# A change to a kernel

A Trainium2 kernel in raw Bass. Each change is traced through the code before it is run; then its result is given, and at the end why.

## The inputs

From the reference program:

~~~python
D_MODEL = 1024
BATCH = 1
SEQ = 256
DEPTH = 2
PLE_DIM = 256
EPS = 1e-6
N_ATTN_HEADS = 8
N_BUCKETS = 32
MAX_DISTANCE = 128
SC_WIDTH = D_MODEL // 2
CONV_WIDTH = 3
SWA_HEADS = N_ATTN_HEADS
SWA_KV_HEADS = 2
SWA_HEAD_DIM = (D_MODEL // 2) // SWA_HEADS
SWA_WINDOW = 128
SWA_BLOCK = 128
SWA_Q_WIDTH = SWA_HEADS * SWA_HEAD_DIM
SWA_KV_WIDTH = SWA_KV_HEADS * SWA_HEAD_DIM
D_IN_EVEN = 3 * SC_WIDTH + SWA_Q_WIDTH + 2 * SWA_KV_WIDTH
MOBA_HEADS = N_ATTN_HEADS
MOBA_HEAD_DIM = D_MODEL // MOBA_HEADS
MOBA_BLOCK = 256
MOBA_TOPK = 3
MOBA_Q_CHUNK = 32
D_FF = ((8 * D_MODEL // 3 + 127) // 128) * 128
N_EXPERTS = 8
TOP_K = 2
D_FF_EXPERT = 7 * D_MODEL // 2
N_EVEN = (DEPTH + 1) // 2
N_ODD = DEPTH // 2
kernel_name = "hybrid_conv_swa_moba_moe_trunk"
_drawn_inputs = setup_inputs
def setup_inputs(seed: int = 0) -> dict:
    key = jax.random.key(seed)
    ks = iter(jax.random.split(key, 40))
    f32 = jnp.float32
    def dense(shape, fan_in):
        return jax.random.normal(next(ks), shape, f32) * (fan_in ** -0.5)
    def gain(shape):
        return 1.0 + 0.05 * jax.random.normal(next(ks), shape, f32)
    return {
        "x": jax.random.normal(next(ks), (BATCH, SEQ, D_MODEL), f32),
        "p": jax.random.normal(next(ks), (DEPTH, BATCH, SEQ, PLE_DIM), f32),
        "rel_bias": 0.5 * jax.random.normal(next(ks), (N_BUCKETS, N_ATTN_HEADS), f32),
        "final_norm": gain((D_MODEL,)),
        "e_norm_mix": gain((N_EVEN, D_MODEL)),
        "e_w_in": dense((N_EVEN, D_MODEL, D_IN_EVEN), D_MODEL),
        "e_conv_w": dense((N_EVEN, CONV_WIDTH, SC_WIDTH), CONV_WIDTH),
        "e_sinks": 0.5 * jax.random.normal(next(ks), (N_EVEN, SWA_HEADS), f32),
        "e_w_out": dense((N_EVEN, SC_WIDTH + SWA_Q_WIDTH, D_MODEL), SC_WIDTH + SWA_Q_WIDTH),
        "e_norm_ffn": gain((N_EVEN, D_MODEL)),
        "e_ffn_gate": dense((N_EVEN, D_MODEL, D_FF), D_MODEL),
        "e_ffn_up": dense((N_EVEN, D_MODEL, D_FF), D_MODEL),
        "e_ffn_down": dense((N_EVEN, D_FF, D_MODEL), D_FF),
        "e_norm_ple": gain((N_EVEN, D_MODEL)),
        "e_ple_gate": dense((N_EVEN, D_MODEL, D_MODEL), D_MODEL),
        "e_ple_proj": dense((N_EVEN, PLE_DIM, D_MODEL), PLE_DIM),
        "o_norm_mix": gain((N_ODD, D_MODEL)),
        "o_w_qkv": dense((N_ODD, D_MODEL, 3 * D_MODEL), D_MODEL),
        "o_w_o": dense((N_ODD, D_MODEL, D_MODEL), D_MODEL),
        "o_norm_ffn": gain((N_ODD, D_MODEL)),
        "o_router": dense((N_ODD, D_MODEL, N_EXPERTS), D_MODEL),
        "o_exp_gate": dense((N_ODD, N_EXPERTS, D_MODEL, D_FF_EXPERT), D_MODEL),
        "o_exp_up": dense((N_ODD, N_EXPERTS, D_MODEL, D_FF_EXPERT), D_MODEL),
        "o_exp_down": dense((N_ODD, N_EXPERTS, D_FF_EXPERT, D_MODEL), D_FF_EXPERT),
        "o_norm_ple": gain((N_ODD, D_MODEL)),
        "o_ple_gate": dense((N_ODD, D_MODEL, D_MODEL), D_MODEL),
        "o_ple_proj": dense((N_ODD, PLE_DIM, D_MODEL), PLE_DIM),
    }
def setup_inputs(seed=0):
    import zlib
    import numpy as np
    out = dict(_drawn_inputs(seed))
    spreads = {}
    factors = {'e_sinks': 4.742, 'o_norm_ple': 66.872, 'e_norm_ple': 3.262, 'o_norm_mix': 2.96}
    for name, (base, spread) in spreads.items():
        noise = np.random.default_rng([zlib.crc32(name.encode()), seed]).standard_normal(out[name].shape)
        drawn = base * np.exp(spread * noise) if base else spread * noise
        out[name] = jnp.asarray(drawn.astype(out[name].dtype))
    for name, factor in factors.items():
        out[name] = (out[name] * factor).astype(out[name].dtype)
    return out
~~~

## The kernel

This version passes the check below. Parts that the changes do not touch are left out, as marked.

~~~python
from contextlib import ExitStack
import numpy as np
import concourse.bass as bass
from concourse import mybir
F32 = mybir.dt.float32
F32R = mybir.dt.float32r
I32 = mybir.dt.int32
ALU = mybir.AluOpType
ACT = mybir.ActivationFunctionType
AX = mybir.AxisListType.X
P = 128
SEQ, D, HEADS, BUCKETS, PLE = 256, 1024, 8, 32, 256
TT = SEQ // P
KC = D // P
EPS = 1e-6
HALF = 512
# ... lines 17 to 25 left out
EXTRA = 3
JOBS = EXPERTS + EXTRA
TILE = 2048
RAW, SPLIT = 6, 3
Q0_T, KV_T, CONV_T = 0, 2, 3
# ... lines 31 to 33 left out
QKV_T = PLE0_T + 5
OUT1_T = QKV_T + 3 * HEADS // 2
# ... lines 36 to 58 left out
    for layer, reach in ((0, SWA_WINDOW), (1, SEQ)):
# ... lines 60 to 64 left out
def trunk(nc, x, p, rel_bias, final_norm, e_norm_mix, e_w_in, e_conv_w, e_sinks, e_w_out,
# ... lines 66 to 71 left out
    with ExitStack() as ctx:
        def sb(name, shape, dt=F32):
            return ctx.enter_context(nc.sbuf_tensor(name, shape, dt))
        def sem(name):
            return ctx.enter_context(nc.semaphore(name))
# ... lines 77 to 80 left out
        xn = sb("xn", [P, TT, D])
# ... lines 82 to 97 left out
        ssq = sb("ssq", [P, 4, TT])
        rstd = sb("rstd", [P, TT])
# ... lines 100 to 110 left out
        v0 = work[:, D + SEQ:D + 2 * SEQ].rearrange("p (t n) -> p t n", t=TT)
# ... lines 112 to 120 left out
        sig = work[:, 2 * D:4 * D].rearrange("p (b n) -> p b n", b=4)
        y_sb = work[:, 2 * D:3 * D]
        pick = work[:, 3 * D:3 * D + 2 * P].rearrange("p (t s) -> p t s", t=TT)
        pick_g = work[:, 3 * D + 2 * P:3 * D + 4 * P].rearrange("p (t s) -> p t s", t=TT)
        place = work[:, 3 * D + 4 * P:3 * D + 6 * P]
        route = work[:, 4 * D:5 * D]
# ... lines 127 to 133 left out
        table_probe = sb("table_probe", [1, 5])
        ident = cst[:, C_IDENT:C_IDENT + P]
        iota = cst[:, C_IOTA:C_IOTA + P]
        bank = [ctx.enter_context(nc.psum_tensor(f"bank{i}", [P, HALF], F32)) for i in range(8)]
        tile_loaded = [sem(f"tile_loaded{i}") for i in range(RAW)]
        hi_made, lo_made, tile_used = sem("hi_made"), sem("lo_made"), sem("tile_used")
        x_loaded, cst_loaded = sem("x_loaded"), sem("cst_loaded")
        diag_in_loaded, aux_loaded = sem("diag_in_loaded"), sem("aux_loaded")
        first_gain_loaded = sem("first_gain_loaded")
        gain_loaded = [sem("gain_loaded0"), sem("gain_loaded1")]
        diag_ready, diag_copied = sem("diag_ready"), sem("diag_copied")
        diag_stored = [sem("diag_stored0"), sem("diag_stored1")]
        bias_loaded = [sem("bias_loaded0"), sem("bias_loaded1")]
        taps_ready, taps_made = sem("taps_ready"), sem("taps_made")
        pT_ready, p_hi_made, p_lo_made = sem("pT_ready"), sem("p_hi_made"), sem("p_lo_made")
        r_hi_made, r_lo_made = sem("r_hi_made"), sem("r_lo_made")
        memsets_done = sem("memsets_done")
        h_ready, squares_made, xn_ready = sem("h_ready"), sem("squares_made"), sem("xn_ready")
        xT_ready, x_hi_made, x_lo_made = sem("xT_ready"), sem("x_hi_made"), sem("x_lo_made")
        vec_step = sem("vec_step")
        q0_made, kv0_made, c_made, b_made = sem("q0_made"), sem("kv0_made"), sem("c_made"), sem("b_made")
        conv_hi_made, conv_lo_made, conv_made = sem("conv_hi_made"), sem("conv_lo_made"), sem("conv_made")
        qkv1_made = sem("qkv1_made")
        scores_ready, negmax_ready, exp_made = sem("scores_ready"), sem("negmax_ready"), sem("exp_made")
        probs_ready, probT_ready, probT_made = sem("probs_ready"), sem("probT_ready"), sem("probT_made")
        oT_ready, oT_hi_made, oT_lo_made = sem("oT_ready"), sem("oT_hi_made"), sem("oT_lo_made")
        silu_made, hid_made = sem("silu_made"), sem("hid_made")
        hid_hi_made, hid_lo_made = sem("hid_hi_made"), sem("hid_lo_made")
        gated_made = sem("gated_made")
        sig_made, proj_made = sem("sig_made"), sem("proj_made")
        logits_ready, route_exp_ready, route_exp_made = sem("logits_ready"), sem("route_exp_ready"), sem("route_exp_made")
        chosen_ready, ranks_ready, jobs_ready = sem("chosen_ready"), sem("ranks_ready"), sem("jobs_ready")
        pick_made, gather_ready, xg_hi_made, xg_lo_made = sem("pick_made"), sem("gather_ready"), sem("xg_hi_made"), sem("xg_lo_made")
        job_read = sem("job_read")
        pickT_ready, place_made = sem("pickT_ready"), sem("place_made")
        e_silu_made, e_hid_made = sem("e_silu_made"), sem("e_hid_made")
        hidT_ready, hidT_hi_made, hidT_lo_made = sem("hidT_ready"), sem("hidT_hi_made"), sem("hidT_lo_made")
        y_made, scatter_ready, scatter_added = sem("y_made"), sem("scatter_ready"), sem("scatter_added")
        out_stored = sem("out_stored")
        sum_ready = sem("sum_ready")
# ... lines 174 to 200 left out
        def norm_groups(i):
            first = 0 if i == 3 else 4
            return [(g, half, t, bank[first + g]) for g, (half, t) in enumerate(QUARTERS)]
        def wait_sum(eng, done, b, n):
            eng.wait_ge(*((tile_used, n + 1) if b == 3 else (sum_ready, 3 * done + b + 1)))
        @block.sync
        def _(sp):
            def load(n, src, slot=None):
                if slot is not None or n >= RAW:
                    sp.wait_ge(lo_made, n - RAW + 1)
                slot = n % RAW if slot is None else slot
                sp.dma_start(raw[:, slot].rearrange("p (c n) -> p c n", c=src.shape[1]), src)\
                  .then_inc(tile_loaded[slot], 16)
            def cols_of(w, c0, n, k0=0, k=KC):
                return w[k0 * P:(k0 + k) * P, c0:c0 + n].rearrange("(c p) n -> p c n", p=P)
            def rows_of(w, pair):
                return w[pair * 2 * P:(pair + 1) * 2 * P, :].rearrange("(c p) n -> p c n", p=P)
            for t in range(TT):
                sp.dma_start(h[:, t], x[0, t * P:(t + 1) * P, :]).then_inc(x_loaded, 16)
            w_in = e_w_in[0]
            for i in range(2):
                load(Q0_T + i, cols_of(w_in, 3 * SC, HALF, 4 * i, 4))
            load(KV_T, cols_of(w_in, 4 * SC, 2 * P))
            sp.wait_ge(diag_stored[0], 16)
            for i in range(2):
                for part, first in enumerate((SC, 2 * SC, 0)):
                    load(CONV_T + 3 * i + part, cols_of(w_in, first + i * 2 * P, 2 * P))
# ... lines 228 to 234 left out
            with sp.Fori(0, (PAIRS - 1) // 2) as r:
# ... lines 236 to 252 left out
            def expert(j, e):
# ... lines 254 to 257 left out
                with sp.Fori(1, BLOCKS) as b:
# ... lines 259 to 264 left out
            with sp.Fori(0, EXPERTS) as j:
                expert(j, j)
            nj = job_count(sp)
            with sp.If(nj > EXPERTS):
                with sp.Fori(EXPERTS, nj) as j:
# ... lines 270 to 279 stand in the diff
                pool.dma_start(gain[:, i % 2], bass.AP(tensor=gains[i].tensor, offset=gains[i].offset, ap=[[0, P], [1, D]]))\
                    .then_inc(gain_loaded[i % 2], 16)
            pool.dma_start(oh, onehots).then_inc(diag_in_loaded, 16)
# ... lines 283 to 291 left out
            def store_diagonals(layer):
                pool.dma_start(diag_dram[layer], diag[:, layer * DIAGS:(layer + 1) * DIAGS].unsqueeze(1)
                               .broadcast_to((HEADS, P, DIAGS))).then_inc(diag_stored[layer], 16)
            def load_bias(layer):
                pool.wait_ge(diag_stored[layer], 16)
                for first, col, n in ((P, 0, P), (0, P, 2 * P)):
                    pool.dma_start(bias[:, :, col:col + n],
                                   bass.AP(tensor=diag_dram.tensor, offset=layer * HEADS * P * DIAGS + P - 1 + first,
                                           ap=[[DIAGS - 1, P], [P * DIAGS, HEADS], [1, n]])).then_inc(bias_loaded[layer], 16)
# ... lines 301 to 305 left out
            for i in range(2, 7):
                pool.wait_ge(xn_ready, 4 * (i - 1))
                load_gain(i)
        @block.scalar
        def _(act):
            act.dma_start(gain[:, 0], bass.AP(tensor=gains[0].tensor, offset=gains[0].offset, ap=[[0, P], [1, D]]))\
               .then_inc(first_gain_loaded, 16)
            act.dma_start(cst[:, :], consts).then_inc(cst_loaded, 16)
            def split(n, slot=None, rounds=None):
                slot = n % RAW if slot is None else slot
                rounds = n // RAW if rounds is None else rounds
                act.wait_ge(tile_loaded[slot], 16 * rounds + 16)
                act.activation(w_hi[:, slot % SPLIT], raw[:, slot], ACT.Copy).then_inc(hi_made, 1)
            def load_table(use, function):
                act.activation(table_probe[:, use:use + 1], cst[0:1, 0:1], function)
            def step(n, slot=None, rounds=None):
                act.wait_ge(tile_used, n + 1)
# ... lines 323 to 330 stand in the diff
                for g, half, t, b in norm_groups(i):
                    act.wait_ge(xT_ready, 4 * i + g + 1)
                    act.activation(x_hi[:, 4 * half:4 * half + 4, t * P:(t + 1) * P],
                                   b[:, :].rearrange("p (c t) -> p c t", c=4), ACT.Copy).then_inc(x_hi_made, 1)
            def attention(layer, lead, extra):
                first = layer * HEADS
                def exponentials(hd):
                    a = first + hd
                    s, st = score[:, a % 2], stat[:, a % 2]
                    act.wait_ge(negmax_ready, a + 1)
                    act.activation(s[:, 0:P], s[:, 0:P], ACT.Exp, bias=st[:, 1, 0:1], accum_out=st[:, 2, 0:1])
                    if layer == 0:
                        act.activation(st[:, 3, :], st[:, 1, :], ACT.Exp, bias=sink[:, hd:hd + 1])
                    act.activation(s[:, P:DIAGS], s[:, P:DIAGS], ACT.Exp, bias=st[:, 1, 1:2],
                                   accum_out=st[:, 2, 1:2]).then_inc(exp_made, 1)
                def output(hd):
                    act.wait_ge(oT_ready, first + hd + 1)
                    dst, src = head_out(layer, hd, m_hi)
                    act.activation(dst, src, ACT.Copy).then_inc(oT_hi_made, 1)
                exponentials(0)
                exponentials(1)
                lead()
                for hd in range(HEADS):
                    extra(hd)
                    if hd:
                        output(hd - 1)
                    act.wait_ge(probT_ready, first + hd + 1)
                    act.activation(probT[:, hd % 2], bank[6][:, 0:DIAGS], ACT.Copy).then_inc(probT_made, 1)
                    if hd + 2 < HEADS:
                        exponentials(hd + 2)
                output(HEADS - 1)
            def split_q():
                for n in range(2):
                    act.wait_ge(tile_loaded[n], 16)
                    for dst, src in zip(by_group(w_hi[:, n], True), by_group(raw[:, n], False)):
                        ins = act.activation(dst, src, ACT.Copy)
                    ins.then_inc(hi_made, 1)
            norm(0, split_q)
            split(KV_T)
            for l in range(2):
# ... lines 371 to 382 stand in the diff
                act.wait_ge(pT_ready, l + 1)
                act.activation(p_hi[:, l], bank[6 + l][:, :].rearrange("p (c t) -> p c t", c=2), ACT.Copy).then_inc(p_hi_made, 1)
            act.activation(r_hi[:, :, :], r_raw[:, :, :], ACT.Copy).then_inc(r_hi_made, 1)
            def beside(hd):
                if hd < 4:
                    conv_tile(hd + 2)
                elif hd % 2:
                    step(OUT0_T + hd // 2 - 2)
            def conv_tile(hd):
                step(CONV_T + hd)
                i, part = hd // 3, hd % 3
                if part == 0:
                    if i:
                        act.wait_ge(conv_made, 1)
                    act.activation(c_sb, bank[(3 * i) % 4][:, :].rearrange("p (j t) -> p j t", j=2), ACT.Copy).then_inc(c_made, 1)
                if part == 2:
                    act.wait_ge(conv_made, i + 1)
                    act.activation(m_hi[:, 2 * i:2 * i + 2], conv_a, ACT.Copy).then_inc(conv_hi_made, 1)
# ... lines 401 to 416 left out
            with act.Fori(0, (PAIRS - 1) // 2) as r:
                for u in range(2):
                    n = FFN_T + 2 + 3 * u
                    ffn_up(n + 6 * r, 1 + u + 2 * r, 1 - u, n % RAW, (rounds(n) + r, rounds(n + 1) + r))
                    step(n + 2 + 6 * r, (n + 2) % RAW, rounds(n + 2) + r)
            def sigmoids(done, n):
                for b in range(4):
                    wait_sum(act, done, b, n)
                    act.activation(sig[:, b], bank[4 + b][:, :], ACT.Sigmoid).then_inc(sig_made, 1)
            norm(2, lambda: step(PLE0_T - 1))
            for i in range(3):
                step(PLE0_T + i)
            load_table(1, ACT.Sigmoid)
            sigmoids(2, PLE0_T + 4)
            norm(3, lambda: step(PLE0_T + 3))
# ... lines 432 to 444 stand in the diff
                if hd >= HEADS - 2:
                    step(OUT1_T + hd - HEADS + 2)
            qkv_tile(0)
            qkv_tile(1)
            attention(1, lambda: qkv_tile(2), beside1)
            step(OUT1_T + 2)
            norm(4, lambda: step(OUT1_T + 3))
# ... lines 452 to 456 left out
            step(PROJ1_T)
            for b in range(4):
                act.activation(proj1[:, b], bank[b][:, :], ACT.Copy).then_inc(proj_made, 1)
            def gathered(j):
                act.wait_ge(gather_ready, j + 1)
                for half in range(2):
                    act.activation(x_hi[:, 4 * half:4 * half + 4, 0:P],
                                   bank[4 + half][:, :].rearrange("p (c t) -> p c t", c=4), ACT.Copy).then_inc(xg_hi_made, 1)
            def expert(j):
# ... lines 466 to 496 left out
                for half in range(2):
                    act.activation(y_sb[:, half * HALF:(half + 1) * HALF], bank[6 + half][:, :], ACT.Copy).then_inc(y_made, 1)
# ... lines 499 to 508 left out
        def _(pe):
# ... lines 510 to 518 left out
            XHL, MHL = (x_hi, x_lo), (m_hi, m_lo)
# ... lines 520 to 540 left out
            def down_tile(n, a, c0, b0, start, stop, slot=None, last=False, norm=None, chunks=(0, 1)):
                wait_tile(n)
                w = w_tile(n if slot is None else slot, D)
                for b in range(4):
                    t, half = b // 2, b % 2
                    if norm is not None and b in (0, 2):
                        wait_chunks(norm, 2 * b)
                    for kk in chunks:
                        three(bank[b0 + b][:, :], both(a, ALL, c0 + kk, slice(t * P, (t + 1) * P)),
                              both(w, ALL, kk, slice(half * HALF, (half + 1) * HALF)),
                              start and kk == 0, stop and kk == 1,
                              None if kk == 0 else tile_used if b == 3 else sum_ready if last else None)
            def norm(i):
                for g, half, t, b in norm_groups(i):
                    pe.wait_ge(xn_ready, 4 * i + g + 1)
                    for c in range(4):
# ... lines 557 to 563 stand in the diff
                    if hd >= 2:
                        pe.wait_ge(negmax_ready, a - 1)
                    if layer == 1:
                        pe.wait_ge(qkv1_made, 3 * (hd // 2) + 2)
                    q, k = qT_of(hd), kT_of(hd)
                    pe.matmul(b[:, 0:P], q[:, 0:P], k[:, 0:P], start=True, stop=True)
                    pe.matmul(b[:, P:DIAGS], q[:, P:SEQ], k, start=True, stop=True).then_inc(scores_ready, 1)
                def output(hd):
                    a = layer * HEADS + hd
                    if layer == 1:
                        pe.wait_ge(qkv1_made, 3 * (hd // 2) + 3)
                    pe.wait_ge(probT_made, a + 1)
                    if hd:
                        pe.wait_ge(oT_lo_made, a)
                    o = head_out(layer, hd, m_hi)[1]
                    v, pT = v_of(hd), probT[:, hd % 2]
                    pe.matmul(o[:, 0:P], v[0], pT[:, 0:P], start=True, stop=True)
                    pe.matmul(o[:, P:SEQ], v[0], pT[:, P:2 * P], start=True, stop=False)
                    pe.matmul(o[:, P:SEQ], v[1], pT[:, 2 * P:DIAGS], start=False, stop=True).then_inc(oT_ready, 1)
                scores(0)
                scores(1)
                lead()
                for hd in range(HEADS):
                    a = layer * HEADS + hd
                    extra(hd)
                    if hd:
                        output(hd - 1)
                    pe.wait_ge(probs_ready, a + 1)
                    for c in range(3):
                        mm = pe.transpose(bank[6][:, c * P:(c + 1) * P], score[:, a % 2, c * P:(c + 1) * P], ident)
# ... lines 594 to 600 stand in the diff
            for l in range(2):
                pe.matmul(bank[2 + l][0:HEADS, 0:DIAGS], rel[:, :], oh[:, l * DIAGS:(l + 1) * DIAGS],
                          start=True, stop=True).then_inc(diag_ready, 1)
            for i in range(2):
                wait_chunks(0, 4 * i)
                wait_tile(Q0_T + i)
                w = w_tile(Q0_T + i, HALF)
                for j in range(4):
                    if j == 2:
                        pe.wait_ge(diag_copied, 2)
                    for k in range(4):
                        three(bank[j][:, 0:SEQ], both(w, ALL, k, slice(j * P, (j + 1) * P)), both(XHL, ALL, 4 * i + k), (i, k) == (0, 0), (i, k) == (1, 3),
                              tile_used if (j, k) == (3, 3) else None)
            wait_tile(KV_T)
            w = w_tile(KV_T, 2 * P)
            for k in range(KC):
                three(bank[4][:, 0:SEQ], both(w, ALL, k, slice(0, P)), both(XHL, ALL, k), k == 0, k == KC - 1)
            token_tile(KV_T, 5, P, P, tile_used)
            def group(hd):
                return slice(SWA_D * (hd // 4), SWA_D * (hd // 4) + SWA_D)
            def out_tile(i, chunks=(0, 1)):
# ... lines 622 to 628 stand in the diff
                    conv_tile(hd + 2)
                else:
                    out_tile(hd // 2 - 2, (hd % 2,))
            def conv_tile(hd):
                if hd == 1:
                    pe.wait_ge(taps_made, 1)
                if hd == 4:
                    pe.wait_ge(c_made, 1)
                if hd == 5:
                    pe.wait_ge(conv_made, 1)
                up_tile(CONV_T + hd, hd % 4)
# ... lines 640 to 646 left out
                                          p_raw[:, l, t, c * P:(c + 1) * P], ident)
                mm.then_inc(pT_ready, 1)
            conv_tile(0)
# ... lines 650 to 658 stand in the diff
            up_tile(FFN_T + 1, 1)
            pe.wait_ge(memsets_done, 2)
            for b in range(4, 8):
# ... lines 662 to 664 left out
            def acc_down(n, a, slot, last):
                wait_tile(n)
                w = w_tile(slot, D)
                for b in range(4):
                    t, half = b // 2, b % 2
                    for kk in range(2):
                        for i, (s, m) in enumerate(PASSES):
                            mm = pe.matmul(bank[4 + b][:, :], a[s][:, kk, t * P:(t + 1) * P],
                                           w[m][:, kk, half * HALF:(half + 1) * HALF], start=False,
                                           stop=last and (kk, i) == (1, 2), skip_group_check=True)
                    if b == 3:
                        mm.then_inc(tile_used, 1)
# ... lines 677 to 689 left out
            def gate(i, n, at):
                norm(i)
                for g in range(4):
                    down_tile(n + g, XHL, 2 * g, 4, g == 0, g == 3, at + g, last=g == 3, norm=None if g else i)
            down_tile(PLE0_T, (p_hi[:, 0], p_lo[:, 0]), 0, 0, True, True)
            gate(2, PLE0_T + 1, PLE0_T + 1)
            norm(3)
            def qkv_tile(i):
                if i >= 4:
                    pe.wait_ge(qkv1_made, i - 3)
                if i % 3 < 2:
                    up_tile(QKV_T + i, i % 4, norm=None if i else 3)
# ... lines 702 to 712 stand in the diff
                if hd >= HEADS - 2:
                    out_tile(hd - HEADS + 2)
            qkv_tile(0)
# ... lines 716 to 724 stand in the diff
            for t in range(TT):
                for k in range(KC):
                    three(bank[4][:, t * EXPERTS:(t + 1) * EXPERTS], both(XHL, ALL, k, slice(t * P, (t + 1) * P)),
                          (r_hi[:, k], r_lo[:, k]), k == 0, k == KC - 1, logits_ready if (t, k) == (1, KC - 1) else None)
            down_tile(PROJ1_T, (p_hi[:, 1], p_lo[:, 1]), 0, 0, True, True)
# ... lines 730 to 744 left out
            def scatter(j):
                pe.wait_ge(y_made, 2 * j + 2)
                pe.wait_ge(place_made, j + 1)
                for q in range(4):
                    pe.matmul(bank[2 + q][:, :], place[:, (q // 2) * P:(q // 2 + 1) * P],
                              y_sb[:, (q % 2) * HALF:(q % 2 + 1) * HALF], start=True, stop=True).then_inc(scatter_ready, 1)
            def expert(j):
# ... lines 752 to 761 left out
                def down(k, b, prev, stop):
                    pe.wait_ge(hidT_lo_made, BLOCKS * j + prev + 1)
                    for i in range(2):
# ... lines 765 to 773 left out
                        mm.then_inc(tile_used, 1)
# ... lines 775 to 786 left out
                pe.wait_ge(scatter_added, 4 * j + 2)
# ... lines 788 to 794 left out
                pe.wait_ge(scatter_added, 4 * j + 4)
# ... lines 796 to 804 left out
        def _(ve):
            steps = [0]
            def link(ins):
                ins.then_inc(vec_step, 1)
                steps[0] += 1
                ve.wait_ge(vec_step, steps[0])
            def split(n, slot=None):
                slot = n % RAW if slot is None else slot % RAW
# ... lines 813 to 821 stand in the diff
                    link(ve.scalar_tensor_tensor(out=b, in0=a, scalar=-0.5, in1=v, op0=ALU.mult, op1=ALU.mult))
                    link(ve.scalar_tensor_tensor(out=y, in0=b, scalar=1.5, in1=y, op0=ALU.add, op1=ALU.mult))
                ve.wait_ge(*((gain_loaded[i % 2], 16 * ((i + 1) // 2)) if i else (first_gain_loaded, 16)))
                for half, t in QUARTERS if i < 6 else [(half, t) for t in range(TT) for half in range(2)]:
                    at = slice(half * HALF, (half + 1) * HALF)
                    ve.scalar_tensor_tensor(out=xn[:, t, at], in0=h[:, t, at], scalar=rstd[:, t:t + 1], in1=gain[:, i % 2, at],
                                            op0=ALU.mult, op1=ALU.mult).then_inc(xn_ready, 1)
# ... lines 829 to 832 left out
                for g, half, t, b in norm_groups(i):
                    ve.wait_ge(x_hi_made, 4 * i + g + 1)
                    at = (slice(None), slice(4 * half, 4 * half + 4), slice(t * P, (t + 1) * P))
                    ve.tensor_tensor(x_lo[at], b[:, :].rearrange("p (c t) -> p c t", c=4), x_hi[at],
                                     ALU.subtract).then_inc(x_lo_made, 1)
            def add_banks(first, done, n):
                for t in range(TT):
# ... lines 840 to 847 stand in the diff
                    a = first + hd
                    s, st = score[:, a % 2], stat[:, a % 2]
                    ve.wait_ge(scores_ready, a + 1)
                    if hd == 0:
                        ve.wait_ge(bias_loaded[layer], 32)
                        ve.wait_ge(diag_stored[1], 16)
                    link(ve.scalar_tensor_tensor(out=s, in0=bank[4 + a % 2][:, 0:DIAGS], scalar=scale, in1=bias[:, hd],
                                                 op0=ALU.mult, op1=ALU.add))
                    ve.tensor_reduce(st[:, 0, 0:1], s[:, 0:P], AX, ALU.max)
                    link(ve.tensor_reduce(st[:, 0, 1:2], s[:, P:DIAGS], AX, ALU.max))
                    if layer == 0:
                        ve.tensor_scalar(st[:, 1, :], st[:, 0, :], sink[:, hd:hd + 1], -1.0, ALU.max, ALU.mult)\
                            .then_inc(negmax_ready, 1)
                    else:
                        ve.tensor_scalar(st[:, 1, :], st[:, 0, :], -1.0, None, ALU.mult).then_inc(negmax_ready, 1)
                def output(hd):
                    ve.wait_ge(oT_hi_made, first + hd + 1)
                    dst, src = head_out(layer, hd, m_lo)
                    ve.tensor_tensor(dst, src, head_out(layer, hd, m_hi)[0], ALU.subtract).then_inc(oT_lo_made, 1)
                maxima(0)
                maxima(1)
                lead()
                for hd in range(HEADS):
                    a = first + hd
                    s, st = score[:, a % 2], stat[:, a % 2]
                    ve.wait_ge(exp_made, a + 1)
                    if layer == 0:
                        link(ve.tensor_tensor(st[:, 2], st[:, 2], st[:, 3], ALU.add))
                    link(ve.reciprocal(st[:, 4], st[:, 2]))
                    ve.tensor_scalar(s[:, 0:P], s[:, 0:P], st[:, 4, 0:1], None, ALU.mult)
                    ve.tensor_scalar(s[:, P:DIAGS], s[:, P:DIAGS], st[:, 4, 1:2], None, ALU.mult).then_inc(probs_ready, 1)
                    extra(hd)
                    if hd:
                        output(hd - 1)
                    if hd + 2 < HEADS:
                        maxima(hd + 2)
                output(HEADS - 1)
            ve.memset(zeros_r[:, :].bitcast(F32), 0.0).then_inc(memsets_done, 1)
            ve.memset(cu[:, :, 0:2], 0.0).then_inc(memsets_done, 1)
            ve.wait_ge(x_loaded, 32)
            def split_q(n):
                ve.wait_ge(hi_made, n + 1)
                for dst, src, hi in zip(by_group(w_lo[:, n], True), by_group(raw[:, n], False), by_group(w_hi[:, n], True)):
                    ins = ve.tensor_tensor(dst, src, hi, ALU.subtract)
                ins.then_inc(lo_made, 1)
            norm(0, lambda: split_q(0))
            split_q(1)
            split(KV_T)
            for i in range(3):
                split(SPLIT + i)
# ... lines 898 to 906 left out
            def beside(hd):
# ... lines 908 to 911 left out
            def conv_tile(hd):
                i, part = hd // 3, hd % 3
                ve.wait_ge(tile_used, CONV_T + hd + 1)
                ps = bank[hd % 4][:, :].rearrange("p (j t) -> p j t", j=2)
                if part == 1:
                    ve.wait_ge(c_made, i + 1)
                    link(ve.tensor_tensor(cu[:, 2 * i:2 * i + 2, 2:SEQ + 2], c_sb, ps, ALU.mult))
                    for tap in range(3):
                        for j in range(2):
                            src, w = cu[:, 2 * i + j, tap:tap + SEQ], conv_w[:, 4 * tap + 2 * i + j:4 * tap + 2 * i + j + 1]
                            if tap == 0:
                                ins = ve.tensor_scalar(conv_y[:, j], src, w, None, ALU.mult)
                            else:
                                ins = ve.scalar_tensor_tensor(out=conv_y[:, j], in0=src, scalar=w, in1=conv_y[:, j],
                                                              op0=ALU.mult, op1=ALU.add)
                        link(ins)
                if part == 2:
                    ve.tensor_tensor(conv_a, conv_y, ps, ALU.mult).then_inc(conv_made, 1)
                    ve.wait_ge(conv_hi_made, i + 1)
                    ve.tensor_tensor(m_lo[:, 2 * i:2 * i + 2], conv_a, m_hi[:, 2 * i:2 * i + 2], ALU.subtract)\
                        .then_inc(conv_lo_made, 1)
                split(CONV_T + hd + SPLIT)
# ... lines 934 to 939 left out
            def hidden(n, i):
                ve.wait_ge(tile_used, n + 1)
# ... lines 942 to 953 left out
            with ve.Fori(0, (PAIRS - 1) // 2) as r:
                for u in range(2):
                    n = FFN_T + 2 + 3 * u
                    i = 1 + u + 2 * r
                    split(n + SPLIT + 6 * r, n + SPLIT)
                    hidden(n + 1 + 6 * r, i)
                    hidden_lo(i, 1 - u)
                    split(n + 1 + SPLIT + 6 * r, n + 1 + SPLIT)
                    split(n + 2 + SPLIT + 6 * r, n + 2 + SPLIT)
            add_banks(4, 1, PLE0_T - 1)
            def embed(l, proj):
                for t in range(TT):
                    for half in range(2):
                        b = 2 * t + half
                        ve.wait_ge(sig_made, 4 * l + b + 1)
# ... lines 969 to 976 stand in the diff
            embed(0, lambda b: bank[b][:, :])
            norm(3)
            split(PLE0_T + 3 + SPLIT)
            split(PLE0_T + 4 + SPLIT)
            def beside1(hd):
                for i in beside1_tiles(hd):
                    split(QKV_T + i + SPLIT)
                if hd >= HEADS - 2:
                    split(OUT1_T + hd - HEADS + 2 + SPLIT)
            split(QKV_T + SPLIT)
            split(QKV_T + 1 + SPLIT)
            attention(1, MOBA_D ** -0.5, lambda: split(QKV_T + 2 + SPLIT), beside1)
            add_banks(0, 3, OUT1_T + 3)
# ... lines 990 to 992 left out
            E = EXPERTS
# ... lines 994 to 1038 left out
            def picks(j):
# ... lines 1040 to 1043 left out
                for t in range(TT):
                    ins = ve.tensor_scalar(pick[:, t], iota, job[:, 0, 0, t:t + 1], None, ALU.is_equal)
                ins.then_inc(pick_made, 1)
            def gathered(j):
                for half in range(2):
                    ve.wait_ge(xg_hi_made, 2 * j + (half + 1))
                    at = x_lo[:, 4 * half:4 * half + 4, 0:P]
                    ve.tensor_tensor(at, bank[4 + half][:, :].rearrange("p (c t) -> p c t", c=4),
                                     x_hi[:, 4 * half:4 * half + 4, 0:P], ALU.subtract).then_inc(xg_lo_made, 1)
            def scattered(j, quarters, last=False):
# ... lines 1054 to 1064 stand in the diff
                    split(n + JOB_TILES * j if b is None else n + JOB_TILES * j + 6 * b, n)
                def hidden_of(k, b, looped):
                    n = MOE_T + k + 1 + JOB_TILES * j
                    ve.wait_ge(tile_used, n + 6 * b if looped else n)
# ... lines 1069 to 1096 left out
            ve.memset(y_sb[:, 0:HALF], 0.0).then_inc(y_made, 1)
            ve.memset(y_sb[:, HALF:D], 0.0).then_inc(y_made, 1)
# ... lines 1099 to 1102 left out
            for o in range(EXTRA):
                ins = ve.scalar_tensor_tensor(out=is_o[:, o], in0=orank, scalar=float(o), in1=over, op0=ALU.is_equal, op1=ALU.mult)
# ... lines 1105 to 1107 left out
            for q, of in enumerate((pos1, gate)):
                for t in range(TT):
                    ins = ve.tensor_tensor(terms[:, q, t], is_o, of[:, t].unsqueeze(1).broadcast_to((P, EXTRA, E)), ALU.mult)
# ... lines 1111 to 1140 left out
~~~

## The check

Each version is built for the chip and then run in the instruction-level simulator with its race detector on. The run must end, and the outputs must be finite and agree with the reference within bounds. A version can fail by a data race, a semaphore race, a deadlock, NaN or inf, wrong values, a read of memory that it has not written, or a refusal by the build. The simulator fills memory that was never written with NaN and refuses most reads of bytes that still belong to an earlier tile. The race detector takes semaphore waits and drains, with what follows from them, as order. Queue order serves between TensorE's matmuls and transposes, except in the row-tile case below; on another engine it does not order a compute instruction's write after an earlier compute instruction's read, whatever the distance. It also counts as data races, when nothing orders them, two engines on one PSUM bank and 32-partition quadrant, reads included; two matmuls from different row tiles of one tiling mode into one bank and quadrant; and two Pool instructions in which different Q7 cores both read or both write the same 16 partitions, the cores being counted from each operand's start partition. A wait on an engine's compute instruction covers its earlier compute instructions. Most reads of SBUF or PSUM bytes last written under another tensor's name are refused, padding included.

## Change 1, to the kernel above

~~~diff
--- before.py
+++ after.py
@@ -270,10 +270,11 @@
                     expert(j, sp.value_load(job_int[0:1, bass.ds(j - EXPERTS, 1)], min_val=0, max_val=EXPERTS - 1))
             for i in range(4):
                 load(JOB_TILES * nj + (GATE1_T + i), rows_of(o_ple_gate[0], i), slot=(GATE1_T + i) % RAW)
-            for t in range(TT):
-                sp.wait_ge(xn_ready, 4 * 6 + 2 * t + 2)
-                sp.dma_start(out[0, t * P:(t + 1) * P, :], xn[:, t]).then_inc(out_stored, 16)
-            sp.wait_ge(out_stored, 16 * TT)
+            for q in range(4):
+                t, cols = q // 2, slice(q % 2 * HALF, (q % 2 + 1) * HALF)
+                sp.wait_ge(xn_ready, 4 * 6 + q + 1)
+                sp.dma_start(out[0, t * P:(t + 1) * P, cols], xn[:, t, cols]).then_inc(out_stored, 16)
+            sp.wait_ge(out_stored, 16 * 4)
         @block.gpsimd
         def _(pool):
             def load_gain(i):
@@ -323,8 +324,11 @@
                 split(n + SPLIT if slot is None else None, None if slot is None else (slot + SPLIT) % RAW, rounds)
             def norm(i, between):
                 for t in range(TT):
-                    act.wait_ge(*((h_ready, TT * (i - 1) + t + 1) if i else (x_loaded, 32)))
-                    act.activation(xn[:, t], h[:, t], ACT.Square, scale=D ** -0.5, accum_out=ssq[:, 0, t:t + 1]).then_inc(squares_made, 1)
+                    for half in range(2):
+                        act.wait_ge(*((h_ready, 4 * (i - 1) + 2 * t + half + 1) if i else (x_loaded, 16 * (t + 1))))
+                        at = slice(half * HALF, (half + 1) * HALF)
+                        act.activation(xn[:, t, at], h[:, t, at], ACT.Square, scale=D ** -0.5,
+                                       accum_out=ssq[:, half, t:t + 1]).then_inc(squares_made, 1)
                 if i == 6:
                     return
                 between()
@@ -371,12 +375,14 @@
                 act.wait_ge(diag_ready, l + 1)
                 act.activation(diag[:, l * DIAGS:(l + 1) * DIAGS], bank[2 + l][0:HEADS, 0:DIAGS], ACT.Copy).then_inc(diag_copied, 1)
             step(Q0_T)
-            step(Q0_T + 1)
+            act.wait_ge(tile_used, Q0_T + 2)
             for j in range(4):
                 act.activation(q0T[:, j], bank[j][:, 0:SEQ], ACT.Copy).then_inc(q0_made, 1)
-            step(KV_T)
+            split(Q0_T + 1 + SPLIT)
+            act.wait_ge(tile_used, KV_T + 1)
             act.activation(k0T, bank[4][:, 0:SEQ], ACT.Copy).then_inc(kv0_made, 1)
             act.activation(v0, bank[5][:, 0:SEQ].rearrange("p (t n) -> p t n", t=TT), ACT.Copy).then_inc(kv0_made, 1)
+            split(KV_T + SPLIT)
             act.wait_ge(taps_ready, 1)
             act.activation(conv_w[:, :], bank[1][:, 0:12], ACT.Copy).then_inc(taps_made, 1)
             for l in range(2):
@@ -432,13 +438,14 @@
             load_table(2, ACT.Exp)
             split(PLE0_T + 4 + SPLIT)
             def qkv_tile(i):
-                step(QKV_T + i)
+                act.wait_ge(tile_used, QKV_T + i + 1)
                 pair, part = i // 3, i % 3
                 if part < 2:
                     dst, src = (q1T, k1T)[part][:, 2 * pair:2 * pair + 2], bank[i % 4][:, :].rearrange("p (j t) -> p j t", j=2)
                 else:
                     dst, src = v1[:, :, pair * 2 * P:(pair + 1) * 2 * P], bank[i % 4][:, :].rearrange("p (t n) -> p t n", t=TT)
                 act.activation(dst, src, ACT.Copy).then_inc(qkv1_made, 1)
+                split(QKV_T + i + SPLIT)
             def beside1(hd):
                 for i in beside1_tiles(hd):
                     qkv_tile(i)
@@ -557,7 +564,7 @@
                         at = (4 * half + c) * P
                         mm = pe.transpose(b[:, c * P:(c + 1) * P], xn[:, t, at:at + P], ident)
                     mm.then_inc(xT_ready, 1)
-            def attention(layer, qT_of, kT_of, v_of, lead, extra):
+            def attention(layer, qT_of, kT_of, v_of, lead, extra, out_tile):
                 def scores(hd):
                     a = layer * HEADS + hd
                     b = bank[4 + a % 2]
@@ -594,7 +601,10 @@
                     mm.then_inc(probT_ready, 1)
                     if hd + 2 < HEADS:
                         scores(hd + 2)
+                out_tile(2)
                 output(HEADS - 1)
+                out_tile(3, (0,))
+                out_tile(3, (1,))
             pe.wait_ge(cst_loaded, 16)
             norm(0)
             pe.wait_ge(diag_in_loaded, 48)
@@ -622,7 +632,7 @@
                 if i == 0:
                     pe.wait_ge(conv_lo_made, 2)
                 if i >= 2:
-                    pe.wait_ge(oT_lo_made, 4 * i - 4)
+                    pe.wait_ge(oT_lo_made, 4 * i - 6 + 2 * chunks[-1])
                 down_tile(OUT0_T + i, MHL, 2 * i, 0, i == 0, i == 3, last=i == 3, chunks=chunks)
             def beside(hd):
                 if hd < 4:
@@ -650,9 +660,7 @@
             pe.wait_ge(kv0_made, 2)
             pe.wait_ge(p_lo_made, 2)
             attention(0, lambda hd: q0T[group(hd), hd % 4], lambda hd: k0T[group(hd)],
-                      lambda hd: [v0[:, t, group(hd)] for t in range(TT)], lambda: conv_tile(1), beside)
-            out_tile(2)
-            out_tile(3)
+                      lambda hd: [v0[:, t, group(hd)] for t in range(TT)], lambda: conv_tile(1), beside, out_tile)
             norm(1)
             HHL = [(hid_hi[parity], hid_lo[parity]) for parity in range(2)]
             up_tile(FFN_T, 0, norm=1)
@@ -702,11 +710,11 @@
                 else:
                     wait_tile(QKV_T + i)
                     token_tile(QKV_T + i, i % 4, 0, 2 * P, tile_used)
-            def out_tile(i):
+            def out_tile(i, chunks=(0, 1)):
                 if i == 0:
                     pe.wait_ge(qkv1_made, 12)
-                pe.wait_ge(oT_lo_made, HEADS + 2 * i + 2)
-                down_tile(OUT1_T + i, MHL, 2 * i, 0, i == 0, i == 3, last=i == 3)
+                pe.wait_ge(oT_lo_made, HEADS + 2 * i + 1 + chunks[-1])
+                down_tile(OUT1_T + i, MHL, 2 * i, 0, i == 0, i == 3, last=i == 3, chunks=chunks)
             def beside1(hd):
                 for i in beside1_tiles(hd):
                     qkv_tile(i)
@@ -716,9 +724,7 @@
             qkv_tile(1)
             attention(1, lambda hd: q1T[:, hd], lambda hd: k1T[:, hd],
                       lambda hd: [v1[:, t, hd * P:(hd + 1) * P] for t in range(TT)],
-                      lambda: qkv_tile(2), beside1)
-            out_tile(2)
-            out_tile(3)
+                      lambda: qkv_tile(2), beside1, out_tile)
             norm(4)
             pe.wait_ge(x_lo_made, 20)
             pe.wait_ge(r_lo_made, 1)
@@ -813,9 +819,9 @@
                 ve.wait_ge(hi_made, n + 1)
                 ve.tensor_tensor(w_lo[:, slot % SPLIT], raw[:, slot], w_hi[:, slot % SPLIT], ALU.subtract).then_inc(lo_made, 1)
             def norm(i, between=None):
-                v, a, b, y = ssq[:, 0], ssq[:, 1], ssq[:, 2], rstd[:, :]
-                ve.wait_ge(squares_made, TT * (i + 1))
-                link(ve.tensor_scalar(v, v, EPS, None, ALU.add))
+                v, a, b, y = ssq[:, 0], ssq[:, 2], ssq[:, 3], rstd[:, :]
+                ve.wait_ge(squares_made, 4 * (i + 1))
+                link(ve.scalar_tensor_tensor(out=v, in0=v, scalar=EPS, in1=ssq[:, 1], op0=ALU.add, op1=ALU.add))
                 link(ve.tensor_scalar(y.bitcast(I32), v.bitcast(I32), -0.5, float(0x5F3759DF), ALU.mult, ALU.add))
                 for _ in range(3):
                     link(ve.tensor_tensor(a, y, y, ALU.mult))
@@ -840,8 +846,7 @@
                     for half in range(2):
                         wait_sum(ve, done, 2 * t + half, n)
                         at = h[:, t, half * HALF:(half + 1) * HALF]
-                        ins = ve.tensor_tensor(at, at, bank[first + 2 * t + half][:, :], ALU.add)
-                    ins.then_inc(h_ready, 1)
+                        ve.tensor_tensor(at, at, bank[first + 2 * t + half][:, :], ALU.add).then_inc(h_ready, 1)
             def attention(layer, scale, lead, extra):
                 first = layer * HEADS
                 def maxima(hd):
@@ -969,8 +974,7 @@
                         ve.tensor_tensor(sig[:, b], sig[:, b], proj(b), ALU.mult).then_inc(gated_made, 1)
                         ve.wait_ge(gated_made, 4 * l + b + 1)
                         at = h[:, t, half * HALF:(half + 1) * HALF]
-                        ins = ve.tensor_tensor(at, at, sig[:, b], ALU.add)
-                    ins.then_inc(h_ready, 1)
+                        ve.tensor_tensor(at, at, sig[:, b], ALU.add).then_inc(h_ready, 1)
             norm(2)
             for i in range(-1, 3):
                 split(PLE0_T + i + SPLIT)
@@ -1054,11 +1058,7 @@
                 for q in quarters:
                     ve.wait_ge(scatter_ready, 4 * j + (q + 1))
                     at = h[:, q // 2, (q % 2) * HALF:(q % 2 + 1) * HALF]
-                    ins = ve.tensor_tensor(at, at, bank[2 + q][:, :], ALU.add)
-                    if not last:
-                        ins.then_inc(scatter_added, 1)
-                    elif q % 2:
-                        ins.then_inc(h_ready, 1)
+                    ve.tensor_tensor(at, at, bank[2 + q][:, :], ALU.add).then_inc(h_ready if last else scatter_added, 1)
             def expert(j):
                 def lo(k, b=None):
                     n = MOE_T + k + SPLIT
~~~

### Trace

1. The diff in order:
   - sync: the output store becomes four half-row DMAs, with `out_stored` waited to 64.
   - scalar `norm`: squares go by half row; waits move to `h_ready` in fours and `x_loaded, 16 * (t + 1)`; sums go to `ssq[:, 0]` and `ssq[:, 1]`.
   - scalar: the Q0, KV and QKV copies move ahead of the next split.
   - PE: `attention` takes `out_tile`; tiles 2 and 3 run around `output(HEADS - 1)`, with new `oT_lo_made` thresholds.
   - vector `norm`: two partial sums, scratch rows 2 and 3, `squares_made` in fours.
   - vector `add_banks`, `embed`, `scattered`: `h_ready` once per half row.

2. Store. For i = 6 the vector `norm` iterates `[(half, t) for t in range(TT) for half in range(2)]`, so xn_ready 25, 26, 27, 28 stand for (t,half) = (0,0), (0,1), (1,0), (1,1). The store for q waits 24+q+1 with t = q//2 and half = q%2: the same pieces. Four increments of 16 make 64, waited in full.

3. `h_ready` counts. Producers before norm 1..6 are add_banks, add_banks, embed 0, add_banks, the last scatter, embed 1: each now gives four. Norm 1 waits 1..4, norm 4 waits 13..16, norm 6 waits 21..24. Each half's add precedes its own increment, in t-major order, the order that scalar waits in. For the last scatter, q order 0..3 gives the same mapping if `quarters` runs so; that call is left out. Counts agree.

4. First trip, i = 0. Scalar executes `act.wait_ge(x_loaded, 16 * (t + 1))`: for t = 0 it waits 16, twice, and for t = 1 it waits 32. The producers are `sp.dma_start(h[:, t], x[0, t * P:(t + 1) * P, :]).then_inc(x_loaded, 16)`, for t = 0 and t = 1, issued back to back on sync with no wait between. Before the change, scalar waited 32, the total of both.
   Can 16 be reached without h[:, 0] having landed? The Trainium skill's page DMA: Bandwidth & Descriptors says that a DMA's count is made up of separate increments by its engines, that two DMAs in flight on one semaphore can fill a wait for the first with increments from the second, and that completion is not FIFO per issuing engine. With a 128-partition tile each DMA posts 16 increments of one: twelve from t = 0 and four from t = 1 make 16 while four engines' share of h[:, 0] is still on its way. Nothing else on scalar before the square stands for h[:, 0]: its earlier work is two DMA issues and perhaps omitted setup lines. The vector engine's `ve.wait_ge(x_loaded, 32)` orders only vector, and scalar has no wait on vector between. So the wait for 16 can be met by different increments, and the square of h[:, 0] may read bytes not yet written. This stays open as a fault.

5. Is that pattern used elsewhere? `diag_in_loaded` is waited at 48 and `bias_loaded[layer]` at 32, both full totals. `tile_loaded` has one semaphore per slot, and refills wait on `lo_made`. `gain_loaded` has one per parity, with `xn_ready` between later loads. None of the printed ones takes a part total while two DMAs are in flight, so step 4 stands alone.

6. Vector `norm`. `ssq` is `[P, 4, TT]`; rows 0 and 1 are written by scalar at both t, so 4 columns are filled before `squares_made` 4(i+1). The scalar_tensor_tensor computes (v + EPS) + row 1, the same mean square. Scratch a = row 2 and b = row 3 are written by the Newton step before they are read. Scalar rewrites rows 0 and 1 for norm i+1 only after an `h_ready` increment that comes later than the linked Newton reads. Clean.

7. xn as scratch for the squares. At norm i+1 scalar writes xn halves after h_ready, which follows banks computed from matmuls after the earlier norm's transposes on PE. Starting after the first half rather than after both still lies behind those transposes. Scalar reads only the h half already announced, while vector writes the other half: disjoint bytes.

8. Scalar reordering. Old `step(Q0_T + 1)` was wait tile_used 2 then split tile 4; the new code waits the same 2, copies banks 0..3, then splits tile 4. For KV the wait is 3, then the copies, then split tile 5. PE needs only tiles 0..2 up to there, already split, so no cycle forms. In `qkv_tile` the wait is QKV_T+i+1, the copy follows, then the split of QKV_T+i+3: the same waits guard `w_hi`. PE's wait `qkv1_made, i - 3` is met sooner.

9. PE `out_tile`, layer 0. Two 64-wide heads fill a chunk, attention chunks begin at chunk 4. Tile 2 whole waits 4*2-6+2 = 4, heads 0..3: right. Tile 3 chunk 0 waits 6, heads 4 and 5; chunk 1 waits 8. Tile 2 runs before `output(7)`, needing lo count 4, already due from `output(3)`. Chunk 1 of tile 3 follows `output(7)`, which produces count 8 by way of scalar and vector. Tile OUT0_T+3 is split by scalar in `step(OUT0_T)` at hd = 5, so no deadlock shows; vector's `beside` body is left out.

10. Layer 1. One head per chunk: tile 2 waits 8+4+1+1 = 14, heads 0..5; tile 3 waits 15 and 16, heads 6 and 7. Right. OUT1_T+3 is split at hd = 6 on both engines. In `down_tile`, increments sit only at kk = 1, so the split of tile 3 into (0,) and (1,) raises `tile_used` once and `sum_ready` three times. The layer 0 call passes the first `out_tile` before the name is rebound, and layer 1 passes the second.

11. Weighing. The counts, chunk thresholds and reordering hold. The wait on `x_loaded` at 16 does not: two unordered DMAs increment the same semaphore, and either can meet it. It is the kernel's first square, before anything else changed, and holds on every schedule as a race that a detector of semaphore waits would name. The resulting unordered read of h[:, 0] is the same fault seen as a data race, ranked second. The forecast is a semaphore race on `x_loaded`.

Verdict before the run: it fails with a semaphore race (chance of passing: 5 in 100).

### Result

The version failed with a semaphore race.

~~~text
SemaphoreRace: Activation (I-500) waits for semaphore $109 x_loaded >= 16, which can be met by SP (I-52) (incremented it to 16) and also by SP (I-53) (incremented it to 32): on hardware the wait may pass after either.
~~~

## Trying a fix

Step 4 found this fault: I-500 is scalar's first wait for `x_loaded` at 16, and I-52 and I-53 are the two loads of `h`. A separate semaphore for each row tile lets scalar count only its own load and keeps the early start.

~~~diff
--- before.py
+++ after.py
@@ -138,5 +138,5 @@
         tile_loaded = [sem(f"tile_loaded{i}") for i in range(RAW)]
         hi_made, lo_made, tile_used = sem("hi_made"), sem("lo_made"), sem("tile_used")
-        x_loaded, cst_loaded = sem("x_loaded"), sem("cst_loaded")
+        x_loaded, cst_loaded = [sem("x_loaded0"), sem("x_loaded1")], sem("cst_loaded")
         diag_in_loaded, aux_loaded = sem("diag_in_loaded"), sem("aux_loaded")
         first_gain_loaded = sem("first_gain_loaded")
@@ -217,5 +217,5 @@
                 return w[pair * 2 * P:(pair + 1) * 2 * P, :].rearrange("(c p) n -> p c n", p=P)
             for t in range(TT):
-                sp.dma_start(h[:, t], x[0, t * P:(t + 1) * P, :]).then_inc(x_loaded, 16)
+                sp.dma_start(h[:, t], x[0, t * P:(t + 1) * P, :]).then_inc(x_loaded[t], 16)
             w_in = e_w_in[0]
             for i in range(2):
@@ -326,5 +326,5 @@
                 for t in range(TT):
                     for half in range(2):
-                        act.wait_ge(*((h_ready, 4 * (i - 1) + 2 * t + half + 1) if i else (x_loaded, 16 * (t + 1))))
+                        act.wait_ge(*((h_ready, 4 * (i - 1) + 2 * t + half + 1) if i else (x_loaded[t], 16)))
                         at = slice(half * HALF, (half + 1) * HALF)
                         act.activation(xn[:, t, at], h[:, t, at], ACT.Square, scale=D ** -0.5,
@@ -890,5 +890,6 @@
             ve.memset(zeros_r[:, :].bitcast(F32), 0.0).then_inc(memsets_done, 1)
             ve.memset(cu[:, :, 0:2], 0.0).then_inc(memsets_done, 1)
-            ve.wait_ge(x_loaded, 32)
+            for t in range(TT):
+                ve.wait_ge(x_loaded[t], 16)
             def split_q(n):
                 ve.wait_ge(hi_made, n + 1)
~~~

Each semaphore now has one DMA and reaches 16 only from it, so neither wait has two candidates. Vector still waits for both loads. The patch adds one semaphore; a use of `x_loaded` in a left-out line would break, but every printed use is patched. A later fault hidden by the first stop is the other risk; the recounted `h_ready`, `oT_lo_made` and `squares_made` thresholds make that unlikely. Chance of passing: 88 in 100.

The patched version passed the check.

The run confirms that the patched lines build and pass the check; the patched version was not run on a chip. It cures the fault: each load has a semaphore of its own. It gives up nothing of the change, since scalar still waits for one load before its first square, and vector still for both. The forecast's doubt about left-out uses of `x_loaded` did not come true.

## Why change 1 failed

With two DMAs on one semaphore, a wait for at least a count is safe from the increment that it did not count only if that increment is ordered after the wait, or after the increment that the wait counted. The second load's is ordered after neither. The Trainium skill's page DMA: Bandwidth & Descriptors gives the ground on hardware. Before the change, `(x_loaded, 32)` protected the square by counting both loads.

A chip could be harmed (not run): the square of `h[:, 0]` may read bytes not yet landed. That page reports stale partitions on trn2 from two in-flight DMAs sharing a semaphore.

The trace in hindsight. The trace's forecast was right, and step 4 decided it by asking which DMA can supply the 16.

Step 3 rested on the left-out call of the last scatter. Step 5 called 48 the full total of `diag_in_loaded`, which rested on left-out loads, since only the load of `oh` is printed. Step 9 rested on vector's left-out `beside` and on the unprinted `head_out`. The patched version changes only the `x_loaded` lines and passes, so in the simulator those doubts are settled.

The second-ranked data race is the same wait seen from the read of `h[:, 0]`; the patched version does not have it.

To carry over. When a wait counts only a part of what its semaphore receives, check that each increment it does not count is ordered after the wait or after the increments that it counts. With several DMAs in flight on one semaphore, a partial count does not say which of them has landed.
